# A change to a kernel

A Trainium2 kernel in raw Bass. Each change is traced through the code before it is run; then its result is given, and at the end why.

## The inputs

From the reference program:

~~~python
D_MODEL = 1024
BATCH = 1
SEQ = 4096
DEPTH = 1
DEC_BATCH = 8
DEC_SEQ = 4
PAST_LEN = 4096
PAGE_SIZE = 128
D_ATTN = D_MODEL // 2
D_RNN = D_MODEL // 2
D_MIX = D_ATTN + D_RNN
HEAD_DIM = 64
N_HEADS = D_ATTN // HEAD_DIM
N_KV_HEADS = 2
N_IDX_HEADS = 8
IDX_HEAD_DIM = 32
TOPK_MAX = 256
Q_BLOCK = 128
ROPE_THETA = 10000.0
CONV_WIDTH = 4
RG_BLOCKS = 8
RG_BLOCK_W = D_RNN // RG_BLOCKS
RG_C = 8.0
N_GROUPS = 4
EXPERTS_PER_GROUP = 8
N_EXPERTS = N_GROUPS * EXPERTS_PER_GROUP
TOP_K_IN_GROUP = 2
D_EXPERT = 256
MOE_BLOCK = 128
NORM_EPS = 1e-6
D_Q = N_HEADS * HEAD_DIM
D_KV = N_KV_HEADS * HEAD_DIM
D_IQ = N_IDX_HEADS * IDX_HEAD_DIM
SPLITS = (D_Q, D_KV, D_KV, D_IQ, IDX_HEAD_DIM, N_IDX_HEADS, D_RNN, D_RNN)
D_IN = D_Q + 2 * D_KV + D_IQ + IDX_HEAD_DIM + N_IDX_HEADS + 2 * D_RNN
kernel_name = 'hymba_dsa_rglru_hmoe_step'
~~~

The reference program's inputs, by name, type and shape:

~~~text
x_prompt: float32 [1, 4096, 1024]
x_sample: float32 [8, 4, 1024]
cache_k: float32 [1, 320, 128, 2, 64]
cache_v: float32 [1, 320, 128, 2, 64]
cache_idx_k: float32 [1, 320, 128, 32]
state_conv: float32 [1, 8, 3, 512]
state_rglru: float32 [1, 8, 512]
page_table: int32 [8, 32]
c_prompt: float32 [1, 1024]
c_sample: float32 [8, 1024]
ada_w: float32 [1, 1024, 6144]
ada_b: float32 [1, 6144]
norm1_g: float32 [1, 1024]
w_in: float32 [1, 1024, 2088]
conv_w: float32 [1, 4, 512]
conv_b: float32 [1, 512]
rg_wa: float32 [1, 8, 64, 64]
rg_ba: float32 [1, 512]
rg_wx: float32 [1, 8, 64, 64]
rg_bx: float32 [1, 512]
rg_lambda: float32 [1, 512]
attn_out_g: float32 [1, 512]
rnn_out_g: float32 [1, 512]
w_out: float32 [1, 1024, 1024]
norm2_g: float32 [1, 1024]
router_grp_w: float32 [1, 1024, 4]
router_grp_b: float32 [1, 4]
router_exp_w: float32 [1, 1024, 32]
router_exp_b: float32 [1, 32]
exp_w_gate: float32 [1, 32, 1024, 256]
exp_w_up: float32 [1, 32, 1024, 256]
exp_w_down: float32 [1, 32, 256, 1024]
final_g: float32 [1024]
~~~

## The kernel

This version passes the check below. Parts that the changes do not touch are left out, as marked.

~~~python
import math
from contextlib import ExitStack, contextmanager
import numpy as np
import concourse.bass as bass
from concourse import mybir
F32 = mybir.dt.float32
BF16 = mybir.dt.bfloat16
I32 = mybir.dt.int32
U32 = mybir.dt.uint32
ALU = mybir.AluOpType
ACT = mybir.ActivationFunctionType
AX = mybir.AxisListType
ds = bass.ds
P = 128
D = 1024
DC = D // P
SEQ = 4096
PT = SEQ // P
T = PT + 1
NS, DECQ = 8, 4
SR = NS * DECQ
NTOK = T * P
NH, NKV, HD = 8, 2, 64
G = NH // NKV
IH, ID = 8, 32
RN = 512
RC = RN // P
# ... lines 28 to 30 left out
TOPK = 256
PAGE = 128
PAST = 4096
NEG = -3.0e38
DROP = -1.0e30
CUT = 512
# ... lines 37 to 40 left out
def wait(e, sem, v):
    if not (isinstance(v, int) and v <= 0):
        e.wait_ge(sem, v)
@contextmanager
def phase_semaphore(nc, name):
    sem = nc.alloc_semaphore(name)
    yield sem
    nc.clear_and_free_semaphores([sem])
@contextmanager
def phase_end(nc):
    yield
    nc.all_engine_barrier()
class Chain:
    def __init__(self, e, sem):
        self.e, self.sem, self.n = e, sem, 0
    def link(self, ins):
# ... lines 57 to 62 stand in the diff
def rms_scale(v, ch, out, ssq, width, k):
    at = 1 if width == D else 2
    ch.link(v.tensor_tensor(out, ssq, k[:, at:at + 1], ALU.mult))
    ch.link(v.tensor_tensor(out, out, k[:, 3:4], ALU.add))
    return v.tensor_tensor(out, out, k[:, 0:1], ALU.pow)
def phase_ada(nc, A, S):
    with ExitStack() as ctx:
        ctx.enter_context(phase_end(nc))
        sb = lambda n, s, d=F32: ctx.enter_context(nc.sbuf_tensor(n, s, d))
        pb = lambda n, s: ctx.enter_context(nc.psum_tensor(n, s, F32))
        R = 1 + NS
        c = sb("ada_c", [R, D]); sg = sb("ada_sg", [R, D]); sc = sb("ada_sc", [R, D])
        cT = sb("ada_cT", [P, DC, R])
        w = sb("ada_w_sb", [P, 2, DC, CUT])
        mod = sb("ada_mod", [R, 6 * D]); bias = sb("ada_bias", [R, 6 * D])
        gain = sb("ada_gain", [R, 2, D])
        zero = sb("ada_zero", [P, D])
        pT = pb("ada_pT", [P, DC, 16]); pm = pb("ada_pm", [P, 2, CUT])
        s = {n: ctx.enter_context(phase_semaphore(nc, "ada_" + n)) for n in
             ("c_loaded", "sig", "silu", "transposed", "cT", "product", "summed", "gains", "zeroed", "stored", "own")}
# ... lines 83 to 85 left out
        with nc.Block() as block:
            @block.sync
            def _(e):
                e.dma_start(c[0:1, :], A["c_prompt"]).then_inc(s["c_loaded"], 16)
                e.dma_start(c[1:R, :], A["c_sample"]).then_inc(s["c_loaded"], 16)
                for n in range(NW):
                    wait(e, s["product"], n - 1)
                    e.dma_start(w[:, n % 2], wv[:, :, n * CUT:(n + 1) * CUT]).then_inc(w_loaded[n % 2], 16)
                e.wait_ge(s["gains"], 2)
                e.dma_start(S["mod"], mod[:, :]).then_inc(s["stored"], 16)
                e.wait_ge(s["zeroed"], 1)
                e.dma_start(S["xs"][SR:P, :], zero[SR:P, :]).then_inc(s["stored"], 16)
                e.dma_start(S["attn"][PT * P + SR:NTOK, :], zero[0:P - SR, 0:RN]).then_inc(s["stored"], 16)
                e.dma_start(S["xs"][0:SR, :], A["x_sample"].rearrange("n t d -> (n t) d")).then_inc(s["stored"], 16)
                for k in range(RC):
                    e.dma_start(S["rnnT"][k, :, SEQ + SR:NTOK], zero[:, 0:P - SR]).then_inc(s["stored"], 16)
                e.wait_ge(s["stored"], 16 * (4 + RC))
# ... lines 103 to 106 left out
            def _(e):
                e.dma_start(bias[:, :], A["ada_b"].partition_broadcast(R) if False else A["ada_b"][0:1, :].to_broadcast([R, 6 * D])).then_inc(s["c_loaded"], 16)
                e.dma_start(gain[:, 0, :], A["norm1_g"][0:1, :].to_broadcast([R, D])).then_inc(s["c_loaded"], 16)
# ... lines 110 to 113 left out
            def _(e):
# ... lines 115 to 120 left out
                for n in range(NW):
                    e.wait_ge(s["product"], n + 1)
                    at = slice(n * CUT, (n + 1) * CUT)
# ... lines 124 to 141 left out
def load_mods(e, S, sem, pr, sa, which):
    n = 0
    for k, m in enumerate(which):
        at = slice(m * D, (m + 1) * D)
# ... lines 146 to 152 left out
def phase_project(nc, A, S):
    with ExitStack() as ctx:
        ctx.enter_context(phase_end(nc))
        sb = lambda n, s, d=F32: ctx.enter_context(nc.sbuf_tensor(n, s, d))
        pb = lambda n, s: ctx.enter_context(nc.psum_tensor(n, s, F32))
# ... lines 158 to 200 left out
        with nc.Block() as block:
            @block.sync
            def _(e):
# ... lines 204 to 206 left out
                def body(st, par):
# ... lines 208 to 219 left out
                    if valid(t):
# ... lines 221 to 232 left out
                        if isinstance(t, int):
                            dst = [S["xrT"][:, :, t * P:(t + 1) * P], S["ygT"][:, :, t * P:(t + 1) * P]]
                        else:
                            dst = [S[k].rearrange("c p (t n) -> c p t n", n=P)[:, :, ds(t, 1), :].rearrange("c p o n -> c p (o n)") for k in ("xrT", "ygT")]
# ... lines 237 to 239 left out
                        dst = S["iq_parts"][tile:tile + 3 * ID, :] if isinstance(t, int) else S["iq_parts"][ds(tile, 3 * ID), :]
                        dst = dst.rearrange("(k r) (a j n) -> j r k a n", k=3, a=2, j=4)
# ... lines 242 to 249 left out
            def stored(e, t, q):
# ... lines 251 to 281 left out
                            e.sem_inc(s["tick"], 1)
# ... lines 283 to 289 left out
            def _(e):
                def body(st, par):
# ... lines 292 to 322 left out
                    if valid(t):
# ... lines 324 to 328 left out
                        else:
                            at = ds(t * P, P) if not isinstance(t, int) else slice(t * P, (t + 1) * P)
# ... lines 331 to 340 left out
            def _(e):
# ... lines 342 to 352 left out
                def body(st, par):
                    t = st
                    if valid(t):
# ... lines 356 to 363 left out
                        for kv in range(NKV):
                            src = zz[:, kv * 256:(kv + 1) * 256].rearrange("p (h a d) -> p h a d", h=G, a=2)
                            dst = qr[:, par, :, kv, :].rearrange("p g (a d) -> p g a d", a=2)
# ... lines 367 to 428 left out
def phase_setup(nc, A, S):
    own = nc.alloc_semaphore("identity_steps")
    with nc.Block() as block:
        @block.gpsimd
        def _(e):
            for k, value in enumerate((-0.5, 1.0 / D, 1.0 / RN, EPS)):
                e.memset(S["norm_k"][:, k:k + 1], value)
            e.memset(S["ident"][:, :], 0.0).then_inc(own, 1)
            e.wait_ge(own, 1)
            e.affine_select(out=S["ident"][:, :], in_=S["ident"][:, :], compare_op=ALU.not_equal, fill=1.0, base=0,
                            pattern=[[-1, P]], channel_multiplier=1).then_inc(own, 1)
            e.wait_ge(own, 2)
def phase_attend(nc, A, S):
    with ExitStack() as ctx:
        ctx.enter_context(phase_end(nc))
        sb = lambda n, s, d=F32: ctx.enter_context(nc.sbuf_tensor(n, s, d))
        pb = lambda n, s: ctx.enter_context(nc.psum_tensor(n, s, F32))
        Q = sb("at_q", [P, NH, P])
        IQH = sb("at_iq_stack", [P, 2, 2, IH, P], BF16)
        QUERY_PARTS = ((0, 0, 1, 1), (0, 2, 1, 2)); KEY_PARTS = ((0, 1, 0, 1), (2, 0, 2, 1))
        r = sb("at_relu", [P, 2, CUT])
        sc = sb("at_score", [P, SEQ])
        cum = sb("at_cum", [P, SEQ])
        high = cum[:, :].bitcast(BF16)[:, 0:SEQ]; byte1 = cum[:, :].bitcast(BF16)[:, SEQ:2 * SEQ]
        byte0 = sb("at_byte0", [P, SEQ], BF16)
        eq = sb("at_eq", [P, SEQ], BF16); drop = sb("at_drop", [P, SEQ], BF16)
        causal = sb("at_causal", [P, 4, CUT])
# ... lines 456 to 472 stand in the diff
        def steps(e, body, restart=None):
            def at(t):
                return (t, t // 4, t % 4) if 0 <= t < PT else None
            body(at(0), None, None, None, 0)
            for g in range(GROUPS):
                for k in (range(4 * g, 4 * g + 4) if g == 0 else (4 * g,)):
                    body(at(k + 1), at(k), at(k - 1), k - 2 if k >= 2 else None, (k + 1) % 2)
                if g == 0:
# ... lines 481 to 488 left out
                body(at(k + 1), at(k), at(k - 1), k - 2, (k + 1) % 2)
            body(None, None, at(PT - 1), PT - 2, 1)
# ... lines 491 to 496 left out
        with nc.Block() as block:
            @block.sync
            def _(e):
                e.dma_start(causal[:, :, :], A["causal_tab"].rearrange("p (a n) -> p a n", a=4)).then_inc(s["setup"], 16)
                e.wait_ge(s["zeroed"], 1)
                def stack(to, source, table, sem):
                    for a, parts in enumerate(table):
                        for b, part in enumerate(parts):
                            e.dma_start(to(slice(32 * b, 32 * b + 32), a), source(slice(32 * b, 32 * b + 32), part)).then_inc(sem, 16)
# ... lines 506 to 517 stand in the diff
                        if not isinstance(t, int) or t >= 2:
                            wait(e, s["dot"], 8 * chunks(g, i) - 8 * (g + 1 if not isinstance(i, int) or i else g))
                        wait(e, s["iq"], STACKED * t)
                        first = t * 3 * ID if isinstance(t, int) else t * (3 * ID)
                        src = S["iq_parts"][first:first + 3 * ID, :] if isinstance(t, int) else S["iq_parts"][ds(first, 3 * ID), :]
                        half = IQH[:, par, :, :, :] if isinstance(par, int) else IQH[:, ds(par, 1), :, :, :].rearrange("p o a h n -> p (o a) h n")
                        stack(lambda rows, a: half[rows, a, :, :].rearrange("p h n -> p (h n)"),
                              lambda rows, part: src[ID * part:ID * part + ID, :], QUERY_PARTS, s["iq"])
                    if done is not None:
                        store(done)
                    if counted:
                        src = spilled(counted[0], 0, 4)
                        for kv in range(NKV):
                            if attended:
                                _, g, i = attended
                                wait(e, s["qk"], 8 * chunks(g, i) + (kv + 1) * G * (g + 1))
                            rows = slice(HD * kv, HD * kv + HD)
                            e.dma_start(Q[rows, kv * G:(kv + 1) * G, :], src[rows]).then_inc(s["q%d" % kv], 16)
                steps(e, body)
                store(PT - 1)
                e.wait_ge(s["stored"], 16 * PT)
            @block.gpsimd
            def _(e):
                e.memset(Q[:, :, :], 0.0).then_inc(s["zeroed"], 1)
# ... lines 542 to 586 stand in the diff
                ident = S["ident"][:, :]
                e.wait_ge(s["keys_stacked"], STACKED)
                def body(scored, counted, attended, done, par):
                    nkI = scored[1] + 1 if scored else 0
                    nkA = attended[1] + 1 if attended else 0
                    baseI = 8 * chunks(*scored[1:]) if scored else 0
                    baseA = 8 * chunks(*attended[1:]) if attended else 0
                    def half(a, h):
# ... lines 595 to 597 left out
                    def dot(h, c):
                        n = h * nkI + c
                        if n == 0:
                            e.wait_ge(s["iq"], STACKED * (scored[0] + 1))
                        wait(e, s["relu"], baseI + n - 1)
                        for a in range(2):
                            last = e.matmul(pD[:, n % 2, :], half(a, h), keys[:, a, c * CUT:(c + 1) * CUT], start=a == 0, stop=a == 1)
                        last.then_inc(s["dot"], 1)
                    def logits(tile, h, c):
# ... lines 607 to 609 left out
                        wait(e, s["ttr"], 8 * chunks(*tile[1:]) + m - 1)
                        e.matmul(pS[:, m % 2, :], Q[:, h, :], KT[:, c * CUT:(c + 1) * CUT], start=True, stop=True).then_inc(s["qk"], 1)
                    def flip_round(h, c):
                        m = h * nkA + c
                        e.wait_ge(s["exp"], baseA + m + 1)
                        wait(e, s["evac"], baseA + m - 1)
                        for j in range(4):
                            last = e.transpose(pT[:, m % 2, j * P:(j + 1) * P], sm[:, h % 2, c * CUT + j * P:c * CUT + (j + 1) * P], ident)
                        last.then_inc(s["tr"], 1)
                    def values(m):
# ... lines 620 to 641 stand in the diff
            @block.vector
            def _(e):
                ch = Chain(e, s["own"])
                e.wait_ge(s["setup"], 16)
                rest = sm[:, 0, :]
                ch.link(e.tensor_copy(eq[:, :], IKT[:, :]))
                ch.link(e.tensor_tensor(rest, IKT[:, :], eq[:, :], ALU.subtract))
                ch.link(e.tensor_copy(drop[:, :], rest))
                ch.link(e.tensor_tensor(byte0[:, :], rest, drop[:, :], ALU.subtract))
                e.sem_inc(s["keys_split"], 1)
                e.wait_ge(s["keys_stacked"], STACKED)
                def masked(i):
                    return causal[:, i, :] if isinstance(i, int) else causal[:, ds(i, 1), :].rearrange("p o n -> p (o n)")
                def body(scored, counted, attended, done, par):
                    nkI = scored[1] + 1 if scored else 0
                    nkA = attended[1] + 1 if attended else 0
                    baseI = 8 * chunks(*scored[1:]) if scored else 0
                    baseA = 8 * chunks(*attended[1:]) if attended else 0
                    def add(h, c):
                        n = h * nkI + c
                        at = sc[:, c * CUT:(c + 1) * CUT]
                        t = scored[0]
                        w = IW[:, t, h:h + 1] if isinstance(t, int) else IW[:, ds(t, 1), h:h + 1].rearrange("p o h -> p (o h)")
# ... lines 665 to 671 stand in the diff
                            e.wait_ge(s["acc"], baseI + n - nkI + 1)
                            e.scalar_tensor_tensor(at, r[:, n % 2, :], w, at, ALU.mult, ALU.add).then_inc(s["acc"], 1)
                    def mask_scores():
                        e.wait_ge(s["acc"], baseI + 8 * nkI)
                        at = sc[:, (nkI - 1) * CUT:nkI * CUT]
                        ch.link(e.tensor_tensor(at, at, masked(scored[2]), ALU.add))
                        e.sem_inc(s["scored"], 1)
                    def read_logits(tile, h, c):
                        nk = tile[1] + 1
                        base, m = 8 * chunks(*tile[1:]), h * nk + c
                        if c == 0 and h > 0:
                            wait(e, s["tr"], base + (h - 1) * nk)
                        elif c == 0 and attended:
                            wait(e, s["tr"], base - nkA)
# ... lines 686 to 792 stand in the diff
    with ExitStack() as ctx:
        ctx.enter_context(phase_end(nc))
        ctx.enter_context(nc.allow_non_contiguous_dma(reason="a few vectors laid along the partitions"))
        sb = lambda n, s, d=F32: ctx.enter_context(nc.sbuf_tensor(n, s, d))
        pb = lambda n, s: ctx.enter_context(nc.psum_tensor(n, s, F32))
        x = sb("rc_x", [P, 2, 3 + SEQ]); yg = sb("rc_yg", [P, 2, SEQ]); xw = sb("rc_xw", [P, 2, NS, 3 + DECQ])
        xs = sb("rc_xs", [P, 2, SR]); ys = sb("rc_ys", [P, 2, SR])
        wa = sb("rc_wa", [P, RC, P]); wx = sb("rc_wx", [P, RC, P])
# ... lines 801 to 808 left out
        names = "zeroed params chunk0 chunk1 conv gates r_done i_done a_done u_done ratio root inner tanh mult y_done stored act_own own pool_own consts softplus e1".split()
        s = {n: ctx.enter_context(phase_semaphore(nc, "rc_" + n)) for n in names}
        segs = [(c, k) for c in range(RC) for k in range(3)]
        L = lambda k: SEG if k < 2 else SR
# ... lines 813 to 816 left out
        with nc.Block() as block:
            @block.sync
            def _(e):
# ... lines 820 to 831 left out
                def load(c):
                    q, sem = c % 2, s[f"chunk{c % 2}"]
                    e.dma_start(x[:, q, 3:], S["xrT"][c, :, 0:SEQ]).then_inc(sem, 16)
                    e.dma_start(yg[:, q, :], S["ygT"][c, :, 0:SEQ]).then_inc(sem, 16)
                    e.dma_start(ys[:, q, :], S["ygT"][c, :, SEQ:SEQ + SR]).then_inc(sem, 16)
                    e.dma_start(xs[:, q, :], S["xrT"][c, :, SEQ:SEQ + SR]).then_inc(sem, 16)
                    for j in range(3):
                        e.dma_start(xw[:, q, :, j], A["state_conv"][0, :, j, c * P:(c + 1) * P].rearrange("q p -> p q")).then_inc(sem, 16)
                load(0)
                load(1)
                for c in range(RC):
                    q = c % 2
                    at = slice(c * P, (c + 1) * P)
                    for k in range(3):
                        e.wait_ge(s["y_done"], 3 * c + k + 1)
                        dst = slice(k * SEG, k * SEG + L(k))
# ... lines 848 to 912 left out
            def _(e):
# ... lines 914 to 951 left out
                for n, (c, k) in enumerate(segs):
# ... lines 953 to 973 left out
                    else:
                        at = lambda ap, j: ap[:, 0:l].rearrange("p (q t) -> p q t", t=DECQ)[:, :, j]
# ... lines 976 to 981 left out
def phase_mix(nc, A, S):
    with ExitStack() as ctx:
        ctx.enter_context(phase_end(nc))
        ctx.enter_context(nc.allow_non_contiguous_dma(reason="a few vectors laid along the partitions"))
        sb = lambda n, s, d=F32: ctx.enter_context(nc.sbuf_tensor(n, s, d))
        pb = lambda n, s: ctx.enter_context(nc.psum_tensor(n, s, F32))
# ... lines 988 to 998 left out
        pT = pb("mx_pT", [P, RC, P]); pss = pb("mx_pss", [P, 1]); pab = pb("mx_pab", [P, 2, CUT]); pTh = pb("mx_pTh", [P, DC, P])
# ... lines 1000 to 1291 left out
def phase_sample(nc, A, S):
    SL = PAST // P
    QP_ = PAGE // SL
    NK = PAST + DECQ
    NR = NH * DECQ
    with ExitStack() as ctx:
        ctx.enter_context(phase_end(nc))
        ctx.enter_context(nc.allow_non_contiguous_dma(reason="a few vectors laid along the partitions"))
        sb = lambda n, s, d=F32: ctx.enter_context(nc.sbuf_tensor(n, s, d))
        pb = lambda n, s: ctx.enter_context(nc.psum_tensor(n, s, F32))
# ... lines 1302 to 1309 left out
        row = sb("sa_row", [SR, NK]); junk = sb("sa_junk", [SR, NK], BF16); eq = sb("sa_eq", [SR, NK], BF16); cum = sb("sa_cum", [SR, NK]); drop = sb("sa_drop", [SR, NK])
        cand = sb("sa_cand", [SR, 1], I32); flip = sb("sa_flip", [SR, 1], I32); cnt = sb("sa_cnt", [SR, 1]); need = sb("sa_need", [SR, 1]); m1 = sb("sa_m1", [SR, 1])
# ... lines 1312 to 1324 left out
        with nc.Block() as block:
            @block.sync
            def _(e):
# ... lines 1328 to 1345 left out
                for q in range(NS):
                    e.wait_ge(s["o"], q + 1)
                    for kv in range(NKV):
                        dst = S["attn"][PT * P + DECQ * q:PT * P + DECQ * (q + 1), kv * 256:(kv + 1) * 256].rearrange("t (g d) -> g t d", g=G)
# ... lines 1350 to 1371 left out
            def _(e):
# ... lines 1373 to 1376 left out
                for c in range(8):
                    e.wait_ge(s["rows_T"], c + 1)
                    dst = row[:, 0:PAST].rearrange("r (p l) -> r l p", l=SL)[:, 4 * c:4 * c + 4, :]
# ... lines 1380 to 1453 left out
            def _(e):
# ... lines 1455 to 1479 left out
                def count(op, value):
                    ch.link(e.tensor_scalar(junk[:, :], row[:, :], value, None, op, ALU.add, accum_out=cnt[:, :]))
# ... lines 1482 to 1526 left out
                    e.tensor_reduce(dp[:, :], lgt[:, :, :].rearrange("p l r -> p r l"), AX.X, ALU.add).then_inc(s["dsum"], 1)
# ... lines 1528 to 1555 left out
        sb = lambda n, s, d=F32: ctx.enter_context(nc.sbuf_tensor(n, s, d))
# ... lines 1557 to 1608 left out
def phase_experts(nc, A, S):
    with ExitStack() as ctx:
        ctx.enter_context(phase_end(nc))
        sb = lambda n, s, d=F32: ctx.enter_context(nc.sbuf_tensor(n, s, d))
        pb = lambda n, s: ctx.enter_context(nc.psum_tensor(n, s, F32))
        FC = FE // P
# ... lines 1615 to 1617 left out
        pT = pb("ex_pT", [P, DC, P]); pg = pb("ex_pg", [P, CUT]); pu = pb("ex_pu", [P, CUT]); pH = pb("ex_pH", [P, FC, P]); pY = pb("ex_pY", [P, 2, CUT])
# ... lines 1619 to 1654 left out
                        e.sem_inc(s["tick"], 1)
# ... lines 1656 to 1667 left out
                            e.sem_inc(s["tick"], 1)
# ... lines 1669 to 1671 left out
                        e.sem_inc(s["tick"], 1)
# ... lines 1673 to 1768 left out
        sb = lambda n, s, d=F32: ctx.enter_context(nc.sbuf_tensor(n, s, d))
# ... lines 1770 to 1839 left out
                            e.sem_inc(s["tick"], 1)
# ... lines 1841 to 1899 left out
    for name, shape, dtype in (
            ("ident", [P, P], F32), ("norm_k", [P, 4], F32),
            ("IW", [P, T, IH], F32),
            ("newT", [P, 2, SR], F32),
            ("BASE", [P, NE], F32),
            ("META", [P, T, 6], F32),
            ("IOTA", [P, NE], F32), ("IOTAI", [P, NE], I32), ("DEC8", [P, EG], F32), ("DECI", [P, EG], I32),
            ("DEST", [P, 2, T], I32), ("TOK", [P, NB], I32), ("WIDX", [P, NB], I32)):
        S[name] = nc.alloc_sbuf_tensor("keep_" + name, shape, dtype)
# ... lines 1909 to 1911 left out
        for name, shape in (("KT", [P, SEQ]), ("IKT", [P, SEQ]), ("V", [P, PT, P])):
# ... lines 1913 to 1933 left out
    arrays, A, S = {}, {}, {}
# ... lines 1935 to 1938 left out
    for name, shape, _ in _OUT:
        S[name] = nc.dram_tensor(f"out_{name}", shape, F32, kind="ExternalOutput").ap()
    for name, shape, dtype in _SCRATCH:
        S[name] = nc.dram_tensor(f"scratch_{name}", shape, dtype, kind="Internal").ap()
# ... lines 1943 to 1945 left out
~~~

## The check

Each version is built for the chip and then run in the instruction-level simulator with its race detector on. The run must end, and the outputs must be finite and agree with the reference within bounds. A version can fail by a data race, a semaphore race, a deadlock, NaN or inf, wrong values, a read of memory that it has not written, or a refusal by the build. The simulator fills memory that was never written with NaN and refuses most reads of bytes that still belong to an earlier tile.

## Change 1, to the kernel above

~~~diff
--- before.py
+++ after.py
@@ -57,6 +57,12 @@
         self.n += 1
         ins.then_inc(self.sem, 1)
         self.e.wait_ge(self.sem, self.n)
+    def then(self, ins):
+        self.n += 1
+        ins.then_inc(self.sem, 1)
+    def ready(self):
+        if self.n:
+            self.e.wait_ge(self.sem, self.n)
     def restart(self):
         self.e.sem_clear(self.sem)
         self.n = 0
@@ -456,17 +462,25 @@
         sm = sb("at_sm", [P, 2, SEQ]); PTs = sb("at_pt_sb", [P, 2, CUT])
         cand = sb("at_cand", [P, 1], I32); flip = sb("at_flip", [P, 1], I32); flipf = sb("at_flipf", [P, 1]); cnt = sb("at_cnt", [P, 1])
         need = sb("at_need", [P, 1]); sgn = sb("at_sgn", [P, 1]); low = sb("at_low", [P, 1]); tau = sb("at_tau", [P, 1]); found1 = sb("at_found", [P, 1])
-        mx = sb("at_mx", [P, SEQ // CUT]); m1 = sb("at_m1", [P, 1]); negm = sb("at_negm", [P, NH])
-        den = sb("at_den", [P, NH, SEQ // CUT]); dsum = sb("at_dsum", [P, 1]); rden = sb("at_rden", [P, NH])
-        out = sb("at_out", [P, RN])
+        mx = sb("at_mx", [P, 2, SEQ // CUT]); negm = sb("at_negm", [P, NH])
+        den = sb("at_den", [P, NH, SEQ // CUT]); dsum = sb("at_dsum", [P, NH]); rden = sb("at_rden", [P, NH])
+        raw = sb("at_raw", [P, NH, HD]); out = sb("at_out", [P, NH, HD])
         pD = pb("at_pD", [P, 2, CUT]); pS = pb("at_pS", [P, 2, CUT]); pT = pb("at_pT", [P, 2, CUT]); pO = pb("at_pO", [P, 2, CUT])
         KT, IKT, V, IW = S["KT"], S["IKT"], S["V"], S["IW"]
         keys = IKT[:, :].bitcast(BF16).rearrange("p (a n) -> p a n", a=2)
         key_parts = (eq, drop, byte0)
-        names = "setup zeroed keys_split keys_stacked iq q0 q1 dot relu acc scored split_high split_low own qk ttr rowmax exp tr evac pvc out_ready kept stored tick".split()
+        names = "setup zeroed keys_split keys_stacked iq q0 q1 dot relu acc scored split_high split_low own qk ttr rowmax exp tr evac pvc raw out_ready kept stored tick".split()
         s = {n: ctx.enter_context(phase_semaphore(nc, "at_" + n)) for n in names}
         GROUPS = PT // 4
         STACKED = 16 * 8
+        FIRST = 5
+        PLAN = [[("high", b) for b in range(25, 19, -1)],
+                [("high", b) for b in range(19, 15, -1)] + [("next", 1)],
+                [("mid", b) for b in range(7, 1, -1)],
+                [("mid", b) for b in (1, 0)] + [("next", 0), ("low", 7)],
+                [("low", b) for b in range(6, 0, -1)],
+                [("low", 0), ("ties", 0)],
+                [], []]
         UNIT = 1.0 / 1024
         def chunks(g, i):
             return i * (g + 1) + 2 * g * (g + 1)
@@ -506,12 +520,12 @@
                 e.wait_ge(s["keys_split"], 1)
                 stack(lambda rows, a: keys[rows, a, :], lambda rows, part: key_parts[part][rows, :], KEY_PARTS, s["keys_stacked"])
                 def store(t):
-                    e.wait_ge(s["out_ready"], 8 * t + 8)
+                    e.wait_ge(s["out_ready"], t + 1)
                     if isinstance(t, int):
                         dst = S["attn"][t * P:(t + 1) * P, :]
                     else:
                         dst = S["attn"].rearrange("(t p) m -> p t m", p=P)[:, ds(t, 1), :].rearrange("p o m -> p (o m)")
-                    e.dma_start(dst, out[:, :]).then_inc(s["stored"], 16)
+                    e.dma_start(dst, out[:, :, :].rearrange("p h d -> p (h d)")).then_inc(s["stored"], 16)
                 def body(scored, counted, attended, done, par):
                     if scored:
                         t, g, i = scored
@@ -542,45 +556,42 @@
             @block.scalar
             def _(e):
                 def body(scored, counted, attended, done, par):
-                    def exp(tile, h, c):
-                        t, g, i = tile
+                    def relu(h, c):
+                        t, g, i = scored
+                        base, n = 8 * chunks(g, i), h * (g + 1) + c
+                        e.wait_ge(s["dot"], base + n + 1)
+                        wait(e, s["acc"], base + n - 1)
+                        e.activation(r[:, n % 2, :], pD[:, n % 2, :], ACT.Relu).then_inc(s["relu"], 1)
+                    def exp(h, c):
                         if c == 0:
-                            e.wait_ge(s["rowmax"], 8 * t + h + 1)
+                            e.wait_ge(s["rowmax"], 8 * attended[0] + h + 1)
                         row = sm[:, h % 2, c * CUT:(c + 1) * CUT]
-                        e.activation(row, row, ACT.Exp, bias=negm[:, h:h + 1], scale=HD ** -0.5,
+                        e.activation(row, row, ACT.Exp, bias=negm[:, h:h + 1], scale=-1.0,
                                      accum_out=den[:, h, c:c + 1]).then_inc(s["exp"], 1)
+                    def turned(h, c):
+                        t, g, i = attended
+                        base, m = 8 * chunks(g, i), h * (g + 1) + c
+                        e.wait_ge(s["tr"], base + m + 1)
+                        wait(e, s["pvc"], base + m - 1)
+                        e.activation(PTs[:, m % 2, :], pT[:, m % 2, :], ACT.Copy).then_inc(s["evac"], 1)
                     for h in range(NH):
-                        if scored:
-                            t, g, i = scored
-                            base, nk = 8 * chunks(g, i), g + 1
-                            for c in range(nk):
-                                n = h * nk + c
-                                e.wait_ge(s["dot"], base + n + 1)
-                                wait(e, s["acc"], base + n - 1)
-                                e.activation(r[:, n % 2, :], pD[:, n % 2, :], ACT.Relu).then_inc(s["relu"], 1)
-                        nxt = attended if h + 1 < NH else counted
-                        split = scored if h + 1 == NH else None
-                        if split:
-                            t = split[0]
-                            N = (split[1] + 1) * CUT
-                            halves = sc[:, 0:N].bitcast(BF16).rearrange("p (n k) -> p n k", k=2)
-                            bytes_ = sc[:, 0:N].bitcast(mybir.dt.uint8).rearrange("p (n k) -> p n k", k=4)
-                            e.wait_ge(s["scored"], t + 1)
-                            wait(e, s["kept"], t)
-                            e.activation(high[:, 0:N], halves[:, :, 1], ACT.Copy).then_inc(s["split_high"], 1)
-                        for c in range(max(x[1] + 1 if x else 0 for x in (nxt, attended, split))):
-                            if nxt and c <= nxt[1]:
-                                exp(nxt, (h + 1) % NH, c)
+                        for c in range(max(x[1] + 1 if x else 0 for x in (scored, attended))):
                             if attended and c <= attended[1]:
-                                t, g, i = attended
-                                base, m = 8 * chunks(g, i), h * (g + 1) + c
-                                e.wait_ge(s["tr"], base + m + 1)
-                                wait(e, s["pvc"], base + m - 1)
-                                e.activation(PTs[:, m % 2, :], pT[:, m % 2, :], ACT.Copy).then_inc(s["evac"], 1)
-                            if split and c <= split[1]:
-                                at = slice(c * CUT, (c + 1) * CUT)
-                                e.activation(byte1[:, at], bytes_[:, at, 1], ACT.Copy).then_inc(s["split_low"], 1)
-                                e.activation(byte0[:, at], bytes_[:, at, 0], ACT.Copy).then_inc(s["split_low"], 1)
+                                exp(h, c)
+                            if scored and c <= scored[1]:
+                                relu(h, c)
+                            if attended and c <= attended[1]:
+                                turned(h, c)
+                    if scored:
+                        t = scored[0]
+                        N = (scored[1] + 1) * CUT
+                        halves = sc[:, 0:N].bitcast(BF16).rearrange("p (n k) -> p n k", k=2)
+                        bytes_ = sc[:, 0:N].bitcast(mybir.dt.uint8).rearrange("p (n k) -> p n k", k=4)
+                        e.wait_ge(s["scored"], t + 1)
+                        wait(e, s["kept"], t)
+                        e.activation(high[:, 0:N], halves[:, :, 1], ACT.Copy).then_inc(s["split_high"], 1)
+                        e.activation(byte1[:, 0:N], bytes_[:, :, 1], ACT.Copy).then_inc(s["split_low"], 1)
+                        e.activation(byte0[:, 0:N], bytes_[:, :, 0], ACT.Copy).then_inc(s["split_low"], 1)
                 steps(e, body)
             @block.tensor
             def _(e):
@@ -620,22 +631,22 @@
                         h, c = divmod(m, nkA)
                         e.wait_ge(s["evac"], baseA + m + 1)
                         if c == 0:
-                            wait(e, s["out_ready"], 8 * attended[0] + h - 1)
+                            wait(e, s["raw"], 8 * attended[0] + h - 1)
                         for j in range(4):
                             k = 4 * c + j
                             last = e.matmul(pO[:, h % 2, 0:P], PTs[:, m % 2, j * P:(j + 1) * P], V[:, k, :], start=k == 0, stop=k == 4 * nkA - 1)
                         last.then_inc(s["pvc"], 1)
                     for h in range(NH):
                         nxt = attended if h + 1 < NH else counted
-                        for c in range(max(nkI, nxt[1] + 1 if nxt else 0)):
+                        for c in range(max(nkI, nkA, nxt[1] + 1 if nxt else 0)):
                             if c < nkI:
                                 dot(h, c)
                             if nxt and c <= nxt[1]:
                                 logits(nxt, (h + 1) % NH, c)
-                        for c in range(nkA):
-                            flip_round(h, c)
-                            if h * nkA + c > 0:
-                                values(h * nkA + c - 1)
+                            if c < nkA:
+                                flip_round(h, c)
+                                if h * nkA + c > 0:
+                                    values(h * nkA + c - 1)
                     if attended:
                         values(8 * nkA - 1)
                 steps(e, body)
@@ -665,7 +676,7 @@
                         e.wait_ge(s["relu"], baseI + n + 1)
                         if h == 0:
                             if c == 0 and counted:
-                                e.wait_ge(s["split_low"], 2 * chunks(*counted[1:]) + 2 * (counted[1] + 1))
+                                e.wait_ge(s["split_low"], 2 * counted[0] + 2)
                                 e.sem_inc(s["tick"], 1)
                             e.tensor_scalar(at, r[:, n % 2, :], w, None, ALU.mult).then_inc(s["acc"], 1)
                         else:
@@ -686,107 +697,132 @@
                         e.wait_ge(s["qk"], base + m + 1)
                         e.sem_inc(s["tick"], 1)
                         at = slice(c * CUT, (c + 1) * CUT)
-                        e.tensor_tensor_reduce(sm[:, h % 2, at], pS[:, m % 2, :], drop[:, at], 1.0, NEG, ALU.add, ALU.max,
-                                               mx[:, c:c + 1]).then_inc(s["ttr"], 1)
+                        e.tensor_tensor_reduce(sm[:, h % 2, at], pS[:, m % 2, :], drop[:, at], -HD ** -0.5, -NEG, ALU.add, ALU.min,
+                                               mx[:, h % 2, c:c + 1]).then_inc(s["ttr"], 1)
                     def row_max(tile, h):
                         nk = tile[1] + 1
                         e.wait_ge(s["ttr"], 8 * chunks(*tile[1:]) + (h + 1) * nk)
-                        ch.link(e.tensor_reduce(m1[:, :], mx[:, 0:nk], AX.X, ALU.max))
-                        e.tensor_scalar(negm[:, h:h + 1], m1[:, :], -HD ** -0.5, None, ALU.mult).then_inc(s["rowmax"], 1)
-                    def finish(h):
+                        e.tensor_reduce(negm[:, h:h + 1], mx[:, h % 2, 0:nk], AX.X, ALU.min).then_inc(s["rowmax"], 1)
+                    def unload(h):
                         e.wait_ge(s["exp"], baseA + (h + 1) * nkA)
-                        ch.link(e.tensor_reduce(dsum[:, :], den[:, h, 0:nkA], AX.X, ALU.add))
-                        ch.link(e.reciprocal(rden[:, h:h + 1], dsum[:, :]))
-                        if h == 0:
-                            wait(e, s["stored"], 16 * attended[0])
+                        ch.then(e.tensor_reduce(dsum[:, h:h + 1], den[:, h, 0:nkA], AX.X, ALU.add))
                         e.wait_ge(s["pvc"], baseA + (h + 1) * nkA)
                         kv = h // G
-                        e.tensor_scalar(out[:, h * HD:(h + 1) * HD], pO[:, h % 2, kv * HD:(kv + 1) * HD], rden[:, h:h + 1], None,
-                                        ALU.mult).then_inc(s["out_ready"], 1)
+                        e.tensor_copy(raw[:, h, :], pO[:, h % 2, kv * HD:(kv + 1) * HD]).then_inc(s["raw"], 1)
+                    def normalize():
+                        ch.ready()
+                        ch.link(e.reciprocal(rden[:, :], dsum[:, :]))
+                        e.wait_ge(s["raw"], 8 * attended[0] + 8)
+                        wait(e, s["stored"], 16 * attended[0])
+                        ch.link(e.tensor_tensor(out[:, :, :], raw[:, :, :], rden[:, :].unsqueeze(2).to_broadcast([P, NH, HD]), ALU.mult))
+                        e.sem_inc(s["out_ready"], 1)
                     def count(row, op, value):
-                        ch.link(e.tensor_scalar(eq[:, 0:row.shape[1]], row, value, None, op, ALU.add, accum_out=cnt[:, :]))
+                        ch.ready()
+                        ch.then(e.tensor_scalar(eq[:, 0:row.shape[1]], row, value, None, op, ALU.add, accum_out=cnt[:, :]))
                     def sign(tile, hi):
                         e.wait_ge(s["split_high"], tile[0] + 1)
                         e.sem_inc(s["tick"], 1)
                         count(hi, ALU.is_ge, 0.0)
+                        ch.ready()
                         ch.link(e.tensor_scalar(need[:, :], cnt[:, :], TOPK - 0.5, None, ALU.is_lt))
                         ch.link(e.tensor_scalar(found1[:, :], need[:, :], -65536.0, None, ALU.mult))
                         ch.link(e.tensor_copy(cand[:, :], found1[:, :]))
                         ch.link(e.tensor_scalar(cand[:, :], cand[:, :], 1 << 30, None, ALU.bitwise_xor))
-                        ch.link(e.tensor_scalar(sgn[:, :], need[:, :], -2 * UNIT, UNIT, ALU.mult, ALU.add))
-                        ch.link(e.tensor_scalar(low[:, :], need[:, :], -255 * UNIT, 128 * UNIT, ALU.mult, ALU.add))
-                    def bits(hi, top, end):
-                        for b in range(top, end - 1, -1):
+                        ch.then(e.tensor_scalar(sgn[:, :], need[:, :], -2 * UNIT, UNIT, ALU.mult, ALU.add))
+                        ch.then(e.tensor_scalar(low[:, :], need[:, :], -255 * UNIT, 128 * UNIT, ALU.mult, ALU.add))
+                    def piece(tile, what, arg, third):
+                        N = (tile[1] + 1) * CUT
+                        hi, k1, k0, mark = high[:, 0:N], byte1[:, 0:N], byte0[:, 0:N], eq[:, 0:N]
+                        if what == "high" and third == 0:
                             count(hi, ALU.is_ge, cand[:, :].bitcast(F32))
-                            ch.link(e.tensor_scalar(flip[:, :], cnt[:, :], TOPK - 0.5, float(1 << b), ALU.is_lt, ALU.mult))
-                            nxt = (1 << (b - 1)) if b > 16 else 0
-                            ch.link(e.scalar_tensor_tensor(cand[:, :], cand[:, :], nxt, flip[:, :], ALU.bitwise_xor, ALU.bitwise_xor))
-                    def next_byte(row, above, found):
-                        mark = eq[:, 0:row.shape[1]]
-                        ch.link(e.tensor_scalar(mark, above, found, -1.0, ALU.is_ge, ALU.add))
-                        ch.link(e.scalar_tensor_tensor(mark, above, found, mark, ALU.is_gt, ALU.add))
-                        ch.link(e.scalar_tensor_tensor(row, row, sgn[:, :], mark, ALU.mult, ALU.add))
-                        ch.link(e.tensor_copy(tau[:, :], low[:, :]))
-                    def byte_bits(row, top, end):
-                        for b in range(top, end - 1, -1):
-                            count(row, ALU.is_ge, tau[:, :])
-                            ch.link(e.tensor_scalar(flipf[:, :], cnt[:, :], TOPK - 0.5, -(1 << b) * UNIT, ALU.is_lt, ALU.mult))
-                            nxt = (1 << (b - 1)) * UNIT if b else 0.0
-                            ch.link(e.scalar_tensor_tensor(tau[:, :], flipf[:, :], nxt, tau[:, :], ALU.add, ALU.add))
-                    def search(tile, part):
+                        elif what == "high" and third == 1:
+                            ch.ready()
+                            ch.then(e.tensor_scalar(flip[:, :], cnt[:, :], TOPK - 0.5, float(1 << arg), ALU.is_lt, ALU.mult))
+                        elif what == "high":
+                            ch.ready()
+                            nxt = (1 << (arg - 1)) if arg > 16 else 0
+                            ch.then(e.scalar_tensor_tensor(cand[:, :], cand[:, :], nxt, flip[:, :], ALU.bitwise_xor, ALU.bitwise_xor))
+                        elif what == "next":
+                            row, above, found = (k1, hi, cand[:, :].bitcast(F32)) if arg == 1 else (k0, k1, found1[:, :])
+                            if third == 0:
+                                if arg == 1:
+                                    e.wait_ge(s["split_low"], 2 * tile[0] + 2)
+                                    e.sem_inc(s["tick"], 1)
+                                else:
+                                    ch.ready()
+                                    ch.then(e.tensor_copy(found1[:, :], tau[:, :]))
+                                ch.ready()
+                                ch.then(e.tensor_scalar(mark, above, found, -1.0, ALU.is_ge, ALU.add))
+                            elif third == 1:
+                                ch.ready()
+                                ch.then(e.scalar_tensor_tensor(mark, above, found, mark, ALU.is_gt, ALU.add))
+                            else:
+                                ch.ready()
+                                ch.then(e.scalar_tensor_tensor(row, row, sgn[:, :], mark, ALU.mult, ALU.add))
+                                ch.then(e.tensor_copy(tau[:, :], low[:, :]))
+                        elif what in ("mid", "low"):
+                            if third == 0:
+                                count(k1 if what == "mid" else k0, ALU.is_ge, tau[:, :])
+                            elif third == 1:
+                                ch.ready()
+                                ch.then(e.tensor_scalar(flipf[:, :], cnt[:, :], TOPK - 0.5, -(1 << arg) * UNIT, ALU.is_lt, ALU.mult))
+                            else:
+                                ch.ready()
+                                nxt = (1 << (arg - 1)) * UNIT if arg else 0.0
+                                ch.then(e.scalar_tensor_tensor(tau[:, :], flipf[:, :], nxt, tau[:, :], ALU.add, ALU.add))
+                        elif what == "ties":
+                            if third == 0:
+                                count(k0, ALU.is_gt, tau[:, :])
+                            elif third == 1:
+                                ch.ready()
+                                ch.then(e.tensor_scalar(need[:, :], cnt[:, :], -1.0, float(TOPK), ALU.mult, ALU.add))
+                                ch.then(e.tensor_scalar(mark, k0, tau[:, :], None, ALU.is_equal))
+                            else:
+                                ch.ready()
+                                ch.then(e.tensor_tensor_scan(cum[:, 0:N], mark, mark, 0.0, ALU.add, ALU.bypass))
+                    def mask_keys(tile):
                         N = (tile[1] + 1) * CUT
-                        hi, k1, k0, mark, kept = high[:, 0:N], byte1[:, 0:N], byte0[:, 0:N], eq[:, 0:N], drop[:, 0:N]
-                        if part == 0:
-                            sign(tile, hi)
-                            bits(hi, 30, 26)
-                        elif part == 1:
-                            bits(hi, 25, 20)
-                        elif part == 2:
-                            bits(hi, 19, 16)
-                            e.wait_ge(s["split_low"], 2 * chunks(*tile[1:]) + 2 * (tile[1] + 1))
-                            e.sem_inc(s["tick"], 1)
-                            next_byte(k1, hi, cand[:, :].bitcast(F32))
-                        elif part == 3:
-                            byte_bits(k1, 7, 2)
-                        elif part == 4:
-                            byte_bits(k1, 1, 0)
-                            ch.link(e.tensor_copy(found1[:, :], tau[:, :]))
-                            next_byte(k0, k1, found1[:, :])
-                        elif part == 5:
-                            byte_bits(k0, 7, 2)
-                        elif part == 6:
-                            byte_bits(k0, 1, 0)
-                            count(k0, ALU.is_gt, tau[:, :])
-                            ch.link(e.tensor_scalar(need[:, :], cnt[:, :], -1.0, float(TOPK), ALU.mult, ALU.add))
-                            ch.link(e.tensor_scalar(mark, k0, tau[:, :], None, ALU.is_equal))
-                            ch.link(e.tensor_tensor_scan(cum[:, 0:N], mark, mark, 0.0, ALU.add, ALU.bypass))
-                        else:
-                            ch.link(e.scalar_tensor_tensor(mark, cum[:, 0:N], need[:, :], mark, ALU.is_gt, ALU.mult))
-                            ch.link(e.tensor_scalar(kept, k0, tau[:, :], DROP, ALU.is_lt, ALU.mult))
-                            ch.link(e.scalar_tensor_tensor(kept, mark, DROP, kept, ALU.mult, ALU.add))
-                            ch.link(e.tensor_tensor(drop[:, N - CUT:N], drop[:, N - CUT:N], masked(tile[2]), ALU.add))
-                            e.sem_inc(s["kept"], 1)
+                        k0, mark, kept = byte0[:, 0:N], eq[:, 0:N], drop[:, 0:N]
+                        ch.ready()
+                        ch.then(e.scalar_tensor_tensor(mark, cum[:, 0:N], need[:, :], mark, ALU.is_gt, ALU.mult))
+                        ch.link(e.tensor_scalar(kept, k0, tau[:, :], DROP, ALU.is_lt, ALU.mult))
+                        ch.link(e.scalar_tensor_tensor(kept, mark, DROP, kept, ALU.mult, ALU.add))
+                        ch.link(e.tensor_tensor(drop[:, N - CUT:N], drop[:, N - CUT:N], masked(tile[2]), ALU.add))
+                        e.sem_inc(s["kept"], 1)
                     for h in range(NH):
                         nxt = attended if h + 1 < NH else counted
-                        for c in range(max(nkI, nxt[1] + 1 if nxt else 0)):
+                        pieces = PLAN[h] if counted else ()
+                        rounds = max(nkI, nkA, nxt[1] + 1 if nxt else 0, 1)
+                        for c in range(rounds):
+                            here = pieces[c * len(pieces) // rounds:(c + 1) * len(pieces) // rounds]
+                            if here:
+                                piece(counted, *here[0], 0)
                             if c < nkI:
                                 add(h, c)
+                            if here:
+                                piece(counted, *here[0], 1)
                             if nxt and c <= nxt[1]:
                                 read_logits(nxt, (h + 1) % NH, c)
+                            for n, one in enumerate(here):
+                                for third in (range(3) if n else (2,)):
+                                    piece(counted, *one, third)
                         if nxt:
                             row_max(nxt, (h + 1) % NH)
+                        if counted and h == NH - 2:
+                            mask_keys(counted)
+                        if attended and h > 0:
+                            unload(h - 1)
                         if scored and h == NH - 1:
                             mask_scores()
-                        if counted and h < NH - 1:
-                            search(counted, h + 1)
-                        elif scored and h == NH - 1:
-                            search(scored, 0)
-                        if attended and h > 0:
-                            finish(h - 1)
+                            sign(scored, high[:, 0:(scored[1] + 1) * CUT])
+                            for b in range(30, 30 - FIRST, -1):
+                                for third in range(3):
+                                    piece(scored, "high", b, third)
                     if attended:
-                        finish(NH - 1)
+                        unload(NH - 1)
+                        normalize()
                         e.wait_ge(s["rowmax"], 8 * attended[0] + (9 if counted else 8))
-                        e.wait_ge(s["out_ready"], 8 * attended[0] + 8)
+                    ch.ready()
                 steps(e, body, ch.restart)
 def phase_recur(nc, A, S):
     SEG = 2048
~~~

### Trace

1. The hunks in diff order.
 - `Chain`: adds `then` (increment, no wait) and `ready` (wait for the full count `n`).
 - Buffers: `mx` becomes `[P, 2, 8]`; `m1` goes; `dsum` becomes `[P, NH]`; `raw` is new at 2 KiB per partition; `out` changes shape, not size. Semaphore `raw`, `FIRST` and `PLAN` are new.
 - Sync: `store` waits for `out_ready` at `t + 1`.
 - Scalar: per chunk `exp`, `relu`, `turned` for the same head; the three splits are whole-row, after all heads.
 - Tensor: `flip_round` and `values` move into the `dot`/`logits` loop; the `pO` guard becomes `raw`.
 - - Vector: `split_low` counts 2 per tile; logits are negated and scaled, with min; `unload` and `normalize` replace `finish`; the search is cut into pieces run around `add` and `read_logits`.

2. Space and operands. The printed attend buffers come to about 120 KiB per partition; `KT`, `IKT`, `V` and `IW` add about 49 KiB. `raw` adds 2 KiB against about 208 KiB usable. PSUM stays at four tensors of two banks. `tensor_copy` reads one PSUM input into SBUF; `normalize` reads only SBUF. Both are legal.

3. Search coverage. `sign` sets bit 30; `FIRST = 5` gives bits 30 to 26 in round 7 of the scoring body. `PLAN` gives 25 to 20, then 19 to 16 and `next 1`, mid 7 to 2, mid 1 and 0 with `next 0` and low 7, low 6 to 1, low 0 and ties. No bit is missing. The slices `c*len//rounds` to `(c+1)*len//rounds` join without gaps: 6 pieces over 1 round give all 6; over 8 rounds they give one or none each.

4. Do the pieces read unfinished results on the vector queue? The Trainium skill's VectorE page says the drain does not make a same-engine read-after-write safe, so each needs a wait. High bit: `count` begins with `ch.ready()`; third 1 has `ch.ready()` before reading `cnt`; third 2 has it before reading `flip`; the next `count` has it before reading `cand`. The `next` piece: `found1` is copied, then `ch.ready()`, then `mark`, `ready`, `mark`, `ready`, `row`; the `tau` copy is awaited by the next `count`. Ties: `need` and `mark` are independent, and the scan has `ready`. In `mask_keys` the first `then` is followed by `link`, which waits for the whole count. In `sign` both `sgn` and `low` read a linked `need`. Every consumer has its wait.

5. Can an interleaved `add` or `read_logits` spoil a piece in progress? `add` writes `sc`; `read_logits` writes `sm` and `mx` and reads `drop`. The pieces touch `high`, `byte1`, `byte0`, `eq`, `cum` and small scalars. `drop` changes only in `mask_keys` at h = 6, after `row_max(attended, 7)` has waited for all 8·nk `ttr` counts. Round 7 then reads head 0 of the counted tile with the new, linked `drop`.

6. `cum` aliases `high` and `byte1`. The scan overwrites both at ties, after `next 0` consumed `byte1`. The next split waits with `wait(e, s["kept"], t)`: scoring tile 2 waits for kept = 2, signalled after tile 1's `mask_keys` read `cum` and `byte0` with links. `next 1` waits for `split_low >= 2 * tile[0] + 2`, which is exactly both splits through that tile. The first `add` of a body waits for the same count before overwriting `sc`.

7. Softmax algebra. `tensor_tensor_reduce` gets scale `-HD ** -0.5`, add, min and a start of 3e38. Taking scale as applied to the sum, `sm` = -0.125(x + drop), a dropped key is +1.25e29, and min gives -0.125·max. `exp` with scale -1 and that bias yields exp(0.125(x - max)), and zero for dropped keys. The printed lines do not prove where scale applies; the Trainium skill does not say. This remains a residual risk.

8. `sm`, `negm` and `den` reuse. `read_logits(h+1, 0)` in round h waits for `tr` = base + h·nk, so heads through h-1 are flipped, including the previous user of that half. Head 0 of the counted tile waits for baseA + 7·nkA, covering head 6. That also puts head 0's exponents before the new `negm[:, 0]`. Could the next tile's `exp` overwrite `den[:, 0]` before `dsum` is read? The `dsum` of head 0 is issued in round 1 and awaited by `mask_keys` in round 6, before `row_max(counted, 0)` releases that `exp`. Later heads are released in the next body, after `normalize` calls `ready`.

9. `mx` parity. `row_max(h)` reads half h%2; that half is next written two heads later. The read waits for `ttr`. The reuse is a later write on the strict-FIFO vector queue with many instructions between.

10. PSUM guards. `values(h, 0)` waits for `raw >= 8t + h - 1`: heads through h-2 copied out of the same bank. For h = 0, 8t - 1 includes the previous tile's head 6, bank 0. `unload(h)` waits for `pvc` at baseA + (h+1)·nkA, the last matmul of that head. `flip_round` waits for `evac` baseA + m - 1 and `turned` for `pvc` baseA + m - 1, both two-deep; each base is a multiple of 8, so parity continues across tiles.

11. Deadlock, a middle round with nk = 2, h = 3. Tensor: dot(3,0), logits(4,0), flip(3,0), values(2,1), dot(3,1), logits(4,1), flip(3,1), values(3,0). Scalar: exp(3,0), relu(3,0), turned(3,0), then chunk 1. `exp` needs row_max(3), from vector round 2. values(2,1) needs turned(2,1), from scalar round 2. values(3,0) needs raw for heads 0 and 1; unload(1) closed vector round 2. Vector's unload(2), ending round 3, needs values(2,1), issued early in tensor round 3. No cycle.

12. With nk = 1, values(h-1) follows flip(h,0) and needs raw through h-3, done at the end of vector round h-2. In round 7, `sign` waits for `split_high`; scalar reaches it after turned(7,*), whose tensor partners need only unload(5), done in round 6, and round 7's reads, already issued. `unload(7)` then meets `values(8*nkA - 1)`. The first body, with only `scored`, and the last, with only `attended`, drop the other waits.

13. Output. `normalize` waits for raw = 8t + 8 and stored = 16t; sync issues `store(done)` for tile t-1 in that body, whose `out_ready` t came in the previous body. At t = 0 the wait is skipped. `raw` is rewritten only after the linked product.

14. Clearing `own`. `ch.ready()` at the body's end waits for every increment before any `restart`; the hidden lines of `steps` hold the placement. All waits use the full count on one engine, so none is ambiguous.

15. Weighing. No access is left unordered and no cycle appears. The riskiest new access is the scan over `cum`, beside the next split of the aliased `high` and `byte1`; `wait(e, s["kept"], t)` with the links before `e.sem_inc(s["kept"], 1)` closes it. The residual risk is the meaning of scale. The version is expected to pass.

Verdict before the run: it passes the check (chance of passing: 82 in 100).

### Result

The version passed the check.

## Why change 1 passed

A near version failed with a data race:

~~~text
RaceCondition: Single-core race (core 0)
READ(at_den) without proper synchronization with prior op WRITE(at_den) which is Activation instruction #384, but this READ is only synchronized with Activation instructions through #381.
Prior Instruction I-4057 : ACT Activation wait:S[at_rowmax]>=9 out=[dt.float32@at_sm_set:[[8192, 128], [1, 512]], dt.float32@at_den_set:[[64, 128], [1, 1]]] in=[dt.float32@at_sm_set:[[8192, 128], [1, 512]], dt.float32@at_negm_set:[[8, 128], [1, 1]], -1, 0] func=ActivationFunctionType.Exp  update:S[at_exp]++1
[cut]
~~~

From that version to this one:

~~~diff
--- before.py
+++ after.py
@@ -463,5 +463,5 @@
         cand = sb("at_cand", [P, 1], I32); flip = sb("at_flip", [P, 1], I32); flipf = sb("at_flipf", [P, 1]); cnt = sb("at_cnt", [P, 1])
         need = sb("at_need", [P, 1]); sgn = sb("at_sgn", [P, 1]); low = sb("at_low", [P, 1]); tau = sb("at_tau", [P, 1]); found1 = sb("at_found", [P, 1])
-        mx = sb("at_mx", [P, SEQ // CUT]); negm = sb("at_negm", [P, NH])
+        mx = sb("at_mx", [P, 2, SEQ // CUT]); negm = sb("at_negm", [P, NH])
         den = sb("at_den", [P, NH, SEQ // CUT]); dsum = sb("at_dsum", [P, NH]); rden = sb("at_rden", [P, NH])
         raw = sb("at_raw", [P, NH, HD]); out = sb("at_out", [P, NH, HD])
@@ -699,16 +699,17 @@
                         at = slice(c * CUT, (c + 1) * CUT)
                         e.tensor_tensor_reduce(sm[:, h % 2, at], pS[:, m % 2, :], drop[:, at], -HD ** -0.5, -NEG, ALU.add, ALU.min,
-                                               mx[:, c:c + 1]).then_inc(s["ttr"], 1)
+                                               mx[:, h % 2, c:c + 1]).then_inc(s["ttr"], 1)
                     def row_max(tile, h):
                         nk = tile[1] + 1
                         e.wait_ge(s["ttr"], 8 * chunks(*tile[1:]) + (h + 1) * nk)
-                        e.tensor_reduce(negm[:, h:h + 1], mx[:, 0:nk], AX.X, ALU.min).then_inc(s["rowmax"], 1)
+                        e.tensor_reduce(negm[:, h:h + 1], mx[:, h % 2, 0:nk], AX.X, ALU.min).then_inc(s["rowmax"], 1)
                     def unload(h):
+                        e.wait_ge(s["exp"], baseA + (h + 1) * nkA)
+                        ch.then(e.tensor_reduce(dsum[:, h:h + 1], den[:, h, 0:nkA], AX.X, ALU.add))
                         e.wait_ge(s["pvc"], baseA + (h + 1) * nkA)
                         kv = h // G
                         e.tensor_copy(raw[:, h, :], pO[:, h % 2, kv * HD:(kv + 1) * HD]).then_inc(s["raw"], 1)
                     def normalize():
-                        e.wait_ge(s["exp"], baseA + 8 * nkA)
-                        ch.link(e.tensor_reduce(dsum[:, :], den[:, :, 0:nkA], AX.X, ALU.add))
+                        ch.ready()
                         ch.link(e.reciprocal(rden[:, :], dsum[:, :]))
                         e.wait_ge(s["raw"], 8 * attended[0] + 8)
~~~

The easiest break was the reuse of `den` between tiles. In round 7 `row_max(nxt, (h + 1) % NH)` raises `rowmax` for head 0 of the next tile, which lets Scalar's next body run `exp(0, c)` into `den[:, 0, ...]` while Vector is still finishing the old tile.

The passing version reads each head's denominator in `unload`: `ch.then(e.tensor_reduce(dsum[:, h:h + 1], den[:, h, 0:nkA], AX.X, ALU.add))`. Head 0's read is issued in round 1, and `mask_keys`, in round 6, waits for it through `ch.ready()`. Later heads are released only in the next body, after `normalize` has called `ch.ready()`.

The near version instead read `den[:, :, 0:nkA]` whole in `normalize`, after `row_max(counted, 0)`. The message names an `Exp` waiting for `at_rowmax` at 9, which is 8·1 + 0 + 1: tile 1, head 0, one chunk. The unsynchronized reader is likely tile 0's `normalize`, whose wait `baseA + 8 * nkA` is 8 and leaves that ninth exponent unordered. The rule, from code and message: a buffer's last read must complete before the signal that releases its next writer.

The kernel before change 1 also read per head, in `finish`, with `link`. The `mx` halves are not what the message concerns.

On a chip. No chip run of this version is shown, and a pass in the simulator leaves that open.

The trace in hindsight. The forecast was right. Step 8 decided it: it asked whether the next tile's `exp` could overwrite `den[:, 0]` and closed it with the early, awaited `dsum`, exactly the order the near version lacked. Two details elsewhere are wrong, without effect on the verdict. Step 6 says the scan overwrites both `high` and `byte1`, but `cum[:, 0:N]` reaches the bytes of `byte1` only where N exceeds 2048. Step 15 calls the scan over `cum` a new access, but the kernel before change 1 already has that scan and the same `wait(e, s["kept"], t)`; the near version broke at `den`.

Step 9 closes on a weak ground, "strict-FIFO vector queue", which by itself puts no wait between the read of `mx` and the later write. The printed line that closes it is `wait(e, s["tr"], base + (h - 1) * nk)`: before head k's first write, head k-2 has been flipped, hence exponentiated, hence its `rowmax` signalled; for head 0 the next branch, `wait(e, s["tr"], base - nkA)`, does the same for the old tile's head 6.

Step 7's doubt over scale is settled for the simulator by the pass. Step 14 rests partly on left-out lines of `steps`; the pass raises no complaint there.

To carry over. When a per-head reduction is moved or merged in a pipelined kernel, find the semaphore increment that releases the next tile's writer of the same buffer, and check that every read of the old values has completed before that increment.
